# A change to a kernel

A Trainium2 kernel in raw Bass. Each change is traced through the code before it is run; then its result is given, and at the end why.

## The inputs

From the reference program:

~~~python
D_MODEL = 1024
BATCH = 1
SEQ = 1024
DEPTH = 2
DEC_BATCH = 1
DEC_SEQ = 32
PAST_LEN = 128
CHUNK = 64
N_MIXERS = 2
N_LAYERS_A = (DEPTH + 1) // 2
N_LAYERS_B = DEPTH // 2
A_HEADS = 16
A_HEAD_DIM = D_MODEL // A_HEADS
A_KV_HEADS = 4
A_GROUP = A_HEADS // A_KV_HEADS
IDX_HEADS = 8
IDX_DIM = 64
TOPK_MAX = 256
A_QBLOCK = CHUNK
A_Q_COLS = A_HEADS * A_HEAD_DIM
A_KV_COLS = A_KV_HEADS * A_HEAD_DIM
IDX_Q_COLS = IDX_HEADS * IDX_DIM
A_SPLITS = (A_Q_COLS, A_Q_COLS + A_KV_COLS, A_Q_COLS + 2 * A_KV_COLS,
            A_Q_COLS + 2 * A_KV_COLS + IDX_Q_COLS, A_Q_COLS + 2 * A_KV_COLS + IDX_Q_COLS + IDX_DIM)
A_IN_COLS = A_SPLITS[-1] + IDX_HEADS
IDX_SCALE = IDX_DIM ** -0.5 * IDX_HEADS ** -0.5
B_HEADS = 8
B_HEAD_DIM = D_MODEL // (2 * B_HEADS)
B_QBLOCK = 128
B_IN_COLS = 3 * B_HEADS * 2 * B_HEAD_DIM
D_FF = -(-8 * D_MODEL // (3 * 256)) * 256
PLE_DIM = 256
ALPHA = (2 * DEPTH) ** 0.25
BETA = (8 * DEPTH) ** -0.25
LN_EPS = 1e-5
_drawn_inputs = setup_inputs
def setup_inputs(seed: int = 0) -> dict:
    key = jax.random.key(seed)
    ks = jax.random.split(key, 24)
    n = jax.random.normal
    f32 = jnp.float32
    return {
        'x_prompt': n(ks[0], (BATCH, SEQ, D_MODEL), f32),
        'x_sample': n(ks[1], (DEC_BATCH, DEC_SEQ, D_MODEL), f32),
        'cache_a_k': n(ks[2], (N_LAYERS_A, DEC_BATCH, PAST_LEN, A_KV_HEADS, A_HEAD_DIM), f32),
        'cache_a_v': n(ks[3], (N_LAYERS_A, DEC_BATCH, PAST_LEN, A_KV_HEADS, A_HEAD_DIM), f32),
        'cache_a_kidx': n(ks[4], (N_LAYERS_A, DEC_BATCH, PAST_LEN, IDX_DIM), f32),
        'cache_b_k': n(ks[5], (N_LAYERS_B, DEC_BATCH, PAST_LEN, B_HEADS, 2 * B_HEAD_DIM), f32),
        'cache_b_v': n(ks[6], (N_LAYERS_B, DEC_BATCH, PAST_LEN, B_HEADS, 2 * B_HEAD_DIM), f32),
        'p_prompt': n(ks[7], (DEPTH, BATCH, SEQ, PLE_DIM), f32),
        'p_sample': n(ks[8], (DEPTH, DEC_BATCH, DEC_SEQ, PLE_DIM), f32),
        'a_w_in': n(ks[9], (N_LAYERS_A, D_MODEL, A_IN_COLS), f32) * D_MODEL ** -0.5,
        'a_w_out': n(ks[10], (N_LAYERS_A, A_Q_COLS, D_MODEL), f32) * (A_Q_COLS ** -0.5 * BETA),
        'b_w_in': n(ks[11], (N_LAYERS_B, D_MODEL, B_IN_COLS), f32) * D_MODEL ** -0.5,
        'b_lambda': n(ks[12], (N_LAYERS_B, 4, B_HEAD_DIM), f32) * 0.1,
        'b_subln': 1.0 + 0.02 * n(ks[13], (N_LAYERS_B, 2 * B_HEAD_DIM), f32),
        'b_w_out': n(ks[14], (N_LAYERS_B, 2 * B_HEADS * B_HEAD_DIM, D_MODEL), f32) * ((2 * B_HEADS * B_HEAD_DIM) ** -0.5 * BETA),
        'ffn_w13': n(ks[15], (DEPTH, D_MODEL, 2 * D_FF), f32) * D_MODEL ** -0.5,
        'ffn_w2': n(ks[16], (DEPTH, D_FF, D_MODEL), f32) * (D_FF ** -0.5 * BETA),
        'ple_w_proj': n(ks[17], (DEPTH, PLE_DIM, D_MODEL), f32) * (PLE_DIM ** -0.5 * BETA),
        'ple_w_gate': n(ks[18], (DEPTH, D_MODEL, D_MODEL), f32) * D_MODEL ** -0.5,
        'ln_gain': 1.0 + 0.02 * n(ks[19], (DEPTH, 2, D_MODEL), f32),
        'ln_bias': 0.02 * n(ks[20], (DEPTH, 2, D_MODEL), f32),
    }
def setup_inputs(seed=0):
    import zlib
    import numpy as np
    out = dict(_drawn_inputs(seed))
    spreads = {}
    factors = {}
    for name, (base, spread) in spreads.items():
        noise = np.random.default_rng([zlib.crc32(name.encode()), seed]).standard_normal(out[name].shape)
        drawn = base * np.exp(spread * noise) if base else spread * noise
        out[name] = __import__('jax').numpy.asarray(drawn.astype(out[name].dtype))
    for name, factor in factors.items():
        out[name] = (out[name] * factor).astype(out[name].dtype)
    return out
~~~

## The kernel

This version passes the check below. Parts that the changes do not touch are left out, as marked.

~~~python
import itertools
import math
from contextlib import ExitStack
import concourse.bass as bass
from concourse import mybir
ALU = mybir.AluOpType
ACT = mybir.ActivationFunctionType
F32 = mybir.dt.float32
F32R = mybir.dt.float32r
BF16, I16, I32 = mybir.dt.bfloat16, mybir.dt.int16, mybir.dt.int32
P = 128
D = 1024
KC = D // P
SEQ, NEW, PAST = 1024, 32, 128
TOK = SEQ + NEW
PIECES = 3
SLOTS = 6
TP = TOK // PIECES
QT = SEQ // P
SAMPLE = QT
CHUNK = 64
KV = 4
IDXH, IDXD = 8, 64
TOPK, TOPK_SAMPLE = 256, (PAST + NEW) // 4
BH = 8
# ... lines 26 to 35 left out
LOWEST = -3.4e38
# ... lines 37 to 42 left out
KEYCOLS = TOK + PAST
VBLK = QT + 2
VNEW, VCACHE = QT, QT + 1
def keys_of(tile):
    return P * (tile + 1) if tile < QT else PAST + NEW
def bias_at(tile):
    return P * tile * (tile + 1) // 2
def logit_parts(tile):
    if tile == SAMPLE:
        return [(0, P, TOK), (P, NEW, SEQ)]
    L = keys_of(tile)
# ... lines 54 to 74 left out
def load_unit(c, sp, phase, i, u, parts, kc):
    s, n = turn(phase, i, u)
    sp.wait_ge(c.split[s], 2 * n + 2)
    for dst, src in parts:
        sp.dma_start(dst(c.w_raw[s][:, 0:kc]), src).then_inc(c.loaded[s], 32 // len(parts))
def whole(t):
    return t
def split_unit(c, pool, phase, i, u, kc):
# ... lines 83 to 87 left out
    nc.gpsimd.tensor_tensor(c.w_hi[s][:, 0:kc], c.w_raw[s][:, 0:kc], zero, ALU.add).then_inc(c.split[s], 1)
# ... lines 89 to 115 left out
def bank(c, b, n=512):
    return c.psum[:, 512 * b:512 * b + n]
A_BLOCKS = {"keys": 19072, "vals": 28544, "v_col": 38944, "rows": 43168, "small": 47264, "shared": 47776}
def load_index(c):
# ... lines 120 to 151 left out
    def sync(sp):
        def x_tile(t):
            src = c.x_rows[tokens(t), :] if t < QT else c.dram["x_sample"][0]
            sp.dma_start(nat[0:rows(t), t], src).then_inc(s_x[GROUP[t]], 16)
# ... lines 156 to 174 left out
        sp.dma_start(lam[:, :], c.dram["b_lambda"].rearrange("l a d -> l (a d)").to_broadcast([P, 256])).then_inc(s_par, 16)
# ... lines 176 to 184 left out
    def pool(g):
        nc.gpsimd.memset(c.zeros[:, :], 0.0).then_inc(s_c, 1)
        nc.gpsimd.memset(c.ident[:, :], 0.0).then_inc(s_c, 1)
# ... lines 188 to 197 left out
    def tensor(pe):
# ... lines 199 to 235 left out
        nc.tensor.transpose(bank(c, 6)[:, 0:66], par[:, :], c.ident[0:66, 0:66]).then_inc(s_t, 1)
        pe.wait_ge(s_ca, 16)
        nc.tensor.transpose(c.psum[0:64, 512 * 7 + 256:512 * 7 + 256 + P], cache[:, :], c.ident[:, :]).then_inc(s_nt, 1)
# ... lines 239 to 249 left out
    def scalar(act):
        def x_high(t):
            for b in (0, 1):
                act.wait_ge(s_t, 2 * t + b + 1)
                nc.scalar.activation(c.x_hi[:, 4 * b:4 * b + 4, tokens(t)], half_bank(t, b), ACT.Copy).then_inc(s_hi, 1)
        def drain(u, t):
            await_piece(c, act, "index", 0, u, t, s_p, u)
            b = 3 * (u % 2) + t
            if u != KIW:
                nc.scalar.activation(qi[:, query_unit(u), piece(t)], bank(c, b, TP), ACT.Copy).then_inc(s_q, 1)
            else:
                nc.scalar.activation(kw[:, piece(t)], c.psum[0:72, 512 * b:512 * b + TP], ACT.Copy).then_inc(s_kw, 1)
# ... lines 262 to 273 left out
        for m in (0, 1):
            nc.scalar.activation(ki[64 * m:64 * m + 64, TOK:KEYCOLS], c.psum[0:64, 512 * 7 + 256:512 * 7 + 256 + P],
                                 ACT.Copy).then_inc(s_kc, 1)
# ... lines 277 to 279 left out
        nc.scalar.activation(lsum[:, 2:4], lsum[:, 0:2], ACT.Exp).then_inc(s_l, 1)
    def vector(v):
# ... lines 282 to 291 left out
        nc.vector.scalar_tensor_tensor(out=c.dist[:, :], in0=c.dist[:, :], scalar=-1.0, in1=c.dist[:, :],
                                       op0=ALU.mult, op1=ALU.max).then_inc(s_c, 1)
        v.wait_ge(s_par, 80)
        for m in (0, 1):
            nc.vector.tensor_tensor_reduce(lamp[:, :], lam[:, P * m:P * m + 64], lam[:, P * m + 64:P * m + P],
                                           1.0, 0.0, ALU.mult, ALU.add, lsum[:, m:m + 1]).then_inc(s_l, 1)
# ... lines 298 to 301 left out
        nc.vector.tensor_scalar(c.rms_gain[:, :], c.params[:, 64:65], 1.0 - LAMBDA_INIT, None,
                                ALU.mult).then_inc(s_lo, 1)
# ... lines 304 to 310 left out
        nc.vector.tensor_copy(kw_nat[0:NEW, 8, :], c.psum[0:NEW, 512 * 7 + 72:512 * 7 + 144]).then_inc(s_nat, 1)
        v.wait_ge(s_nat, 3)
        nc.vector.tensor_scalar(c.idx_w[:, 0:QT, :], kw_nat[:, 0:QT, 64:72], IDX_SCALE, None, ALU.mult).then_inc(s_nat, 1)
        nc.vector.tensor_scalar(c.idx_w[0:NEW, QT, :], kw_nat[0:NEW, QT, 64:72], IDX_SCALE, None,
                                ALU.mult).then_inc(s_nat, 1)
# ... lines 316 to 318 left out
        nc.vector.tensor_scalar(c.neg_lam[:, :], c.neg_lam[:, :], -LAMBDA_INIT, None, ALU.add).then_inc(s_l, 1)
# ... lines 320 to 336 left out
def mixer_a(c):
    nc = c.nc
    name = "attnA"
    keys = c.at("keysA", [P, 2, KEYCOLS], F32, A_BLOCKS["keys"])
    vals = c.at("valsA", [P, VBLK, KV, 65], F32, A_BLOCKS["vals"])
    v_col = c.at("v_colA", [P, TOK], F32, A_BLOCKS["v_col"])
    kc_nat = c.at("k_cacheA", [P, 256], F32, A_BLOCKS["v_col"] + 4 * 800)
    o_nat = c.at("o_natA", [P, 2, 2, 2, 64], F32, A_BLOCKS["v_col"])
    k_rows = c.at("k_rowsA", [P, 2, 4, P], F32, A_BLOCKS["rows"])
    tie = c.at("tieA", [P, SEQ], BF16, A_BLOCKS["rows"])
    rank = c.at("rankA", [P, SEQ], I16, A_BLOCKS["rows"] + 2048)
    small = A_BLOCKS["small"]
# ... lines 349 to 355 left out
    above, top8, lowest, inverse = column("above"), column("top8", n=8), column("lowest", n=6), column("inverse", n=8)
    bits = level[:, :].bitcast(I32)
    bound = c.psum[:, 512:518]
    level_bits = c.psum[:, 520:526].bitcast(I32)
    assert small <= A_BLOCKS["shared"]
    sh = A_BLOCKS["shared"]
    o_flat = c.o_col[:, :, :].rearrange("p k t -> p (k t)")
    relu = [o_flat[:, 5 * TOK + 1024 * j:5 * TOK + 1024 * j + 1024].rearrange("p (m k) -> p m k", m=2) for j in range(3)]
    junk = {t: c.at(f"junk{t}", [P, keys_of(t)], BF16, sh + 2048 * (t - 2)) for t in range(2, QT)}
    prob = c.at("probA", [P, 3, 2, SEQ], F32, sh)
    pt = c.at("ptA", [P, 4, 4, P], F32, sh + 24576)
    queries = c.o_col
    S = lambda n: c.sem(n + "A")
    s_dot, s_relu, s_acc, s_top = c.sem("dots"), c.sem("relu_done"), c.sem("scores_added"), c.sem("top_steps")
    s_level, s_signs, s_flip, s_mask = S("level_set"), S("signs_counted"), S("scores_flipped"), S("mask_steps")
    s_piece, s_drained, s_rt, s_rows = S("pieces"), S("pieces_read"), S("rows_transposed"), S("rows_read")
    s_ones, s_cache, s_kout, s_vout = S("ones_set"), S("cache_loaded"), [S("k_rows_stored0"), S("k_rows_stored1")], S("v_rows_stored")
# ... lines 373 to 378 stand in the diff
                  (2, 1, 2): (1, 2), (3, 0, 2): (2, 0), (3, 1, 2): (2, 1), (3, 2, 2): (2, 2), (5, 0, 2): (4, 0),
                  (5, 1, 2): (4, 1), (5, 2, 2): (4, 2)}
    row_order = list(ROWS_AFTER.values())
    subs = [(n, t, part) for n in range(12) for t in range(PIECES) for part in range(3)]
    cells = [(t, ch, part) for t in (7, 6, 5, 4, 3, 2, SAMPLE) for ch in range(4)
             for part in range(2 if 4 <= t < SAMPLE else 1)]
    sub_after = {x: n for n, x in enumerate((*range(1, 32, 3), *range(32, len(cells), 2)))}
    FIRST = len(sub_after)
# ... lines 387 to 392 left out
    reader_of = [max([p + 1 for p in range(q) if bank_of[p] == bank_of[q]], default=0) for q in range(36)]
    piece_bank = lambda q: bank(c, bank_of[q], TP)
    BETWEEN = 3
    between = subs[FIRST:FIRST + BETWEEN]
    in_pass = lambda b: subs[FIRST + BETWEEN + (LEFT - BETWEEN) * b // 31:FIRST + BETWEEN + (LEFT - BETWEEN) * (b + 1) // 31]
    ON_ACT = (6, 7)
    ON_DVE = (2, 3, 4, 5)
# ... lines 400 to 406 stand in the diff
        at = P * (QT - 1 - t) if t < QT else SEQ - 2 * P
        return c.dist[:, at:at + keys_of(t)] if t < QT else c.dist[0:NEW, at:at + PAST + NEW]
    def height(t):
        return P if t < QT else NEW
    def key_parts(t):
        if t == SAMPLE:
            return [(0, P, TOK), (P, NEW, SEQ)]
        L = keys_of(t)
        return [(a, min(512, L - a), a) for a in range(0, L, 512)]
    def parts_of(t):
        return 2 if 4 <= t < SAMPLE else 1
    def cell_keys(x):
        t, _, part = cells[x]
        if t == SAMPLE:
            return PAST + NEW, [(0, P, TOK), (P, NEW, SEQ)]
        size = min(512, keys_of(t) - 512 * part)
        return size, [(0, size, 512 * part)]
    def cell_bank(x, m, n, a, size):
# ... lines 425 to 430 stand in the diff
    def groups(t):
        b = first_blocks(t)
        return [b[j:j + 4] for j in range(0, len(b), 4)]
    def turns(g):
        gs = groups(g // 8)
        return [(m, j) for m in (0, 1) for j in range(len(gs))]
    turns_before, act_before, dve_before = [0], [0], [0]
    for g in range(STEPS):
# ... lines 439 to 448 left out
    def sync(sp):
        def weights(n):
            kind, x = UNITS[n]
            if kind == "Q":
                c2, h = x // 4, x % 4
                at = 512 * c2 + 64 * h
# ... lines 455 to 460 left out
        def k_out(x, r):
# ... lines 462 to 464 left out
            if r < 2:
                dst = c.dram["new_a_k_prompt"][0, 0, 512 * r:512 * r + 512, cols].rearrange("(t p) h d -> p t (h d)", p=P)
                sp.dma_start(dst, k_rows[:, k % 2]).then_inc(s_kout[k % 2], 16)
            else:
                dst = c.dram["new_a_k_sample"][0, 0, :, cols].rearrange("s h d -> s (h d)")
                sp.dma_start(dst, k_rows[0:NEW, k % 2, 0]).then_inc(s_kout[k % 2], 16)
        c.inputs_read(sp)
        sp.dma_start(kc_nat[:, :], c.dram["cache_a_k"][0, 0].rearrange("s h d -> s (h d)")).then_inc(s_cache, 16)
        sp.dma_start(vals[:, VCACHE, :, 0:64], c.dram["cache_a_v"][0, 0]).then_inc(s_cache, 16)
# ... lines 474 to 482 left out
        for kv in range(KV):
            sp.dma_start(c.dram["new_a_v_prompt"][0, 0].rearrange("(t p) h d -> p t h d", p=P)[:, :, kv, :],
                         vals[:, 0:QT, kv, 0:64]).then_inc(s_vout, 16)
        sp.dma_start(c.dram["new_a_v_sample"][0, 0], vals[0:NEW, VNEW, :, 0:64]).then_inc(s_vout, 16)
# ... lines 487 to 492 left out
    def tensor(pe):
# ... lines 494 to 524 left out
        def turn_rows(n, r):
# ... lines 526 to 530 left out
            b = bank(c, 7)
            for j, t in enumerate(row_tiles(r)):
                cols = height(t)
                src = keys[:, x, P * t:P * t + cols] if kind == "K" else v_col[:, P * t:P * t + cols]
                mm = nc.tensor.transpose(b[0:cols, P * j:P * j + P], src, c.ident[:, :])
            if kind == "K" and r == 2:
                pe.wait_ge(s_cache, 32)
                mm = nc.tensor.transpose(b[:, P:2 * P], kc_nat[:, P * x:P * x + P], c.ident[:, :])
# ... lines 539 to 568 stand in the diff
            else:
                pe.wait_ge(s_cpv, dve_before[g] + k // 2 + 1)
            grp = g // 2
# ... lines 572 to 590 stand in the diff
                c.keys_ready(pe, x)
            dots(x)
            if x == min(sub_after):
                c.banks_read(pe)
            if x in sub_after:
                project(*subs[sub_after[x]])
        for sub in subs[FIRST:FIRST + LEFT]:
            project(*sub)
# ... lines 599 to 601 left out
        for g in range(STEPS + 3):
            n = len(turns(g - 2)) if 2 <= g < STEPS + 2 else 0
# ... lines 604 to 607 left out
            if g < STEPS:
# ... lines 609 to 617 left out
    def scalar(act):
        def drain(n, t):
# ... lines 620 to 622 left out
            src = piece_bank(q)
            if kind == "K":
                ins = nc.scalar.activation(keys[:, x, piece(t)], src, ACT.Copy)
            elif kind == "V":
                ins = nc.scalar.activation(v_col[:, piece(t)], src, ACT.Copy)
            else:
                c2, h = x // 4, x % 4
                ins = nc.scalar.activation(queries[:, 4 * c2 + 2 * (h % 2) + h // 2, piece(t)], src, ACT.Copy,
                                           scale=c.q_scale[:, x:x + 1])
            ins.then_inc(s_drained, 1)
        def rows(n, r):
# ... lines 634 to 637 left out
            if kind == "K":
# ... lines 639 to 641 left out
                if r < 2:
                    ins = nc.scalar.activation(k_rows[:, s % 2], b.rearrange("p (t d) -> p t d", t=4), ACT.Copy)
                else:
                    nc.scalar.activation(keys[:, x, TOK:KEYCOLS], b[:, P:2 * P], ACT.Copy)
                    ins = nc.scalar.activation(k_rows[0:NEW, s % 2, 0], b[0:NEW, 0:P], ACT.Copy)
            elif r < 2:
                ins = nc.scalar.activation(vals[:, 4 * r:4 * r + 4, 2 * x:2 * x + 2, 0:64],
                                           b.rearrange("p (t h d) -> p t h d", t=4, h=2), ACT.Copy)
            else:
                ins = nc.scalar.activation(vals[0:NEW, VNEW, 2 * x:2 * x + 2, 0:64],
                                           b[0:NEW, 0:P].rearrange("p (h d) -> p h d", h=2), ACT.Copy)
            ins.then_inc(s_rows, 1)
        def after(sub):
            n, t, part = sub
            if part == 2:
                drain(n, t)
            if sub in ROWS_AFTER:
# ... lines 659 to 668 stand in the diff
            act.wait_ge(s_tr, turns_before[g] + k + 1)
            if g:
# ... lines 671 to 688 stand in the diff
            act.wait_ge(s_dot, 2 * x + 2)
            if x >= 3:
                act.wait_ge(s_acc, 2 * x - 4)
            src = cell_bank(x, 0, n, 0, 1024).rearrange("p (m k) -> p m k", m=2)
            nc.scalar.activation(relu[x % 3][0:n, :, 0:size], src[:, :, 0:size], ACT.Relu).then_inc(s_relu, 1)
            if x in sub_after:
                after(subs[sub_after[x]])
        act.wait_ge(s_acc, 2 * len(cells))
        act.wait_ge(s_flip, 1)
        for t in ON_ACT:
            nc.scalar.activation(junk[t][:, :], score(t), ACT.Sign,
# ... lines 700 to 703 left out
        for t in ON_ACT:
            nc.scalar.activation(score(t), score(t), ACT.Copy, scale=sign[:, t - 2:t - 1]).then_inc(s_signs, 1)
        for b in range(31):
# ... lines 707 to 709 left out
            for t in ON_ACT:
                nc.scalar.activation(junk[t][:, :], score(t), ACT.Sign, bias=level[:, t - 2:t - 1],
# ... lines 712 to 714 left out
        for g in range(STEPS + 3):
            n = len(turns(g - 2)) if 2 <= g < STEPS + 2 else 0
            if n:
                copy_turned(g - 2, 0)
            if 1 <= g <= STEPS:
# ... lines 720 to 728 left out
    def vector(v):
        c.constants_set(v)
        nc.vector.memset(vals[:, :, :, 64:65], 1.0).then_inc(s_ones, 1)
        for t in (0, 1):
            nc.vector.tensor_copy(score(t), dist_of(t)).then_inc(s_top, 1)
        v.wait_ge(s_top, 2)
        for t in (0, 1):
            nc.vector.memset(score(t)[0:64, keys_of(t) - CHUNK:keys_of(t)], BIG).then_inc(s_top, 1)
        done = 4
        for x, (t, ch, part) in enumerate(cells):
            n, L, size = height(t), keys_of(t), cell_keys(x)[0]
            sums = score(t)[:, 512 * part:512 * part + size]
            for m in (0, 1):
# ... lines 742 to 744 left out
                weight = c.idx_w[0:n, t, h:h + 1]
                if h == 0:
                    nc.vector.tensor_scalar(sums, relu[x % 3][0:n, 0, 0:size], weight, None, ALU.mult).then_inc(s_acc, 1)
                else:
                    v.wait_ge(s_acc, 2 * x + m - (2 if m == 0 and parts_of(t) == 2 else 0))
                    nc.vector.scalar_tensor_tensor(out=sums, in0=relu[x % 3][0:n, m, 0:size], scalar=weight, in1=sums,
                                                   op0=ALU.mult, op1=ALU.add).then_inc(s_acc, 1)
            if ch == 3 and part == parts_of(t) - 1 and t < QT:
                v.wait_ge(s_acc, 2 * x + 2)
                nc.vector.memset(score(t)[0:64, L - CHUNK:L], BARRED).then_inc(s_flip if t == ON_ACT[0] else s_top, 1)
# ... lines 755 to 771 left out
        nc.vector.tensor_scalar(sign[:, :], above[:, :], 2.0, -1.0, ALU.mult, ALU.add).then_inc(s_flip, 1)
        for t in ranked:
            L, j = keys_of(t), slice(t - 2, t - 1)
            nc.vector.tensor_scalar(wanted[:, j], above[:, j], float(2 * TOPK - 1 - L), float(L - TOPK + 1), ALU.mult,
                                    ALU.add).then_inc(s_top, 1)
            f, o = (2.0, float(L)) if t in ON_ACT else (1.0, 0.0)
            nc.vector.tensor_scalar(bound[:, j], above[:, j], f * (2 * TOPK - 1 - L), f * (L - TOPK + 1) - o, ALU.mult,
                                    ALU.add).then_inc(s_top, 1)
        done += 12
        v.wait_ge(s_flip, 2)
        for t in ON_DVE:
            nc.vector.tensor_scalar(score(t), score(t), sign[:, t - 2:t - 1], None, ALU.mult).then_inc(s_top, 1)
# ... lines 784 to 786 left out
        for b in range(31):
            bit = 30 - b
            for t in ON_DVE:
                nc.vector.tensor_scalar(junk[t][:, :], score(t), level[:, t - 2:t - 1], 0.0, ALU.is_ge,
                                        ALU.add, accum_out=count[:, t - 2:t - 1]).then_inc(s_top, 1)
# ... lines 792 to 796 left out
            nc.vector.tensor_scalar(level_bits[:, :], missed[:, :], 0.0, float(2 ** bit), ALU.is_lt,
                                    ALU.mult).then_inc(s_top, 1)
# ... lines 799 to 803 left out
        nc.vector.tensor_scalar(level[:, ND:6], level[:, ND:6], -1.0, None, ALU.mult).then_inc(s_top, 1)
        v.wait_ge(s_top, done + 1)
        nc.vector.scalar_tensor_tensor(out=level[:, :], in0=level[:, :], scalar=TINY, in1=level[:, :], op0=ALU.is_ge,
                                       op1=ALU.mult).then_inc(s_mask, 1)
# ... lines 808 to 810 left out
        def settle():
# ... lines 812 to 814 left out
            nc.vector.tensor_scalar(above[:, a], level[:, a], 1.25 * 2.0 ** -24, None, ALU.mult).then_inc(s_mask, 1)
            v.wait_ge(s_mask, masks + 1)
            nc.vector.tensor_tensor(above[:, a], above[:, a], level[:, a], ALU.add).then_inc(s_mask, 1)
            masks += 2
            yield
            for t in ON_ACT:
                v.wait_ge(s_mask, masks)
                nc.vector.tensor_scalar(tie[:, 0:keys_of(t)], score(t), above[:, t - 2:t - 1], 0.0, ALU.is_ge,
                                        ALU.add, accum_out=count[:, t - 2:t - 1]).then_inc(s_mask, 1)
# ... lines 824 to 828 left out
            nc.vector.tensor_tensor(above[:, a], above[:, a], missed[:, a], ALU.mult).then_inc(s_mask, 1)
# ... lines 830 to 833 left out
        def masking(t):
# ... lines 835 to 839 left out
            nc.vector.tensor_scalar(y, y, level[:, j:j + 1], sign[:, j:j + 1], ALU.subtract, ALU.mult).then_inc(s_mask, 1)
# ... lines 841 to 843 left out
            nc.vector.tensor_scalar(tied, y, 0.0, 0.0, ALU.is_gt, ALU.add, accum_out=count[:, j:j + 1]).then_inc(s_mask, 1)
# ... lines 845 to 848 left out
            nc.vector.tensor_scalar(count[:, j:j + 1], count[:, j:j + 1], -1.0, float(TOPK), ALU.mult,
                                    ALU.add).then_inc(s_mask, 1)
# ... lines 851 to 853 left out
            nc.vector.tensor_tensor_scan(order, tied, tied, 0.0, ALU.add, ALU.max).then_inc(s_mask, 1)
            masks += 1
            yield
            v.wait_ge(s_mask, masks)
            nc.vector.scalar_tensor_tensor(out=tied, in0=order, scalar=count[:, j:j + 1], in1=tied, op0=ALU.is_gt,
                                           op1=ALU.mult).then_inc(s_mask, 1)
            masks += 1
            yield
            v.wait_ge(s_mask, masks)
            nc.vector.scalar_tensor_tensor(out=tied, in0=y, scalar=0.0, in1=tied, op0=ALU.is_lt,
                                           op1=ALU.add).then_inc(s_mask, 1)
            masks += 1
            yield
            v.wait_ge(s_mask, masks)
            nc.vector.scalar_tensor_tensor(out=y, in0=tied, scalar=BIG, in1=dist_of(t), op0=ALU.mult,
                                           op1=ALU.add).then_inc(s_mask, 1)
            masks += 1
            yield
        def mask_sample():
            nonlocal masks
            y = score(SAMPLE)
            for r in range(TOPK_SAMPLE // 8):
# ... lines 876 to 878 left out
                nc.vector.match_replace(y, top8[0:NEW, :], y, TAKEN).then_inc(s_mask, 1)
                masks += 2
                yield
            v.wait_ge(s_mask, masks)
            nc.vector.tensor_scalar(y, y, TAKEN_BELOW, BIG, ALU.is_ge, ALU.mult).then_inc(s_mask, 1)
            masks += 1
            v.wait_ge(s_mask, masks)
# ... lines 886 to 898 stand in the diff
            v.wait_ge(s_tr, turns_before[g] + k + 1)
            if g:
# ... lines 901 to 920 stand in the diff
            if g % 8 == 0 and g < STEPS:
                t = g // 8
                for _ in later:
                    pass
                if t + 2 <= SAMPLE:
# ... lines 926 to 931 stand in the diff
            if n:
                copy_turned(g - 2, 1)
            if g < STEPS:
                read_logits(g, 0)
            if n > 2:
                copy_turned(g - 2, 3)
            if g < STEPS:
                read_logits(g, 1)
                for _ in itertools.islice(later, 2):
# ... lines 941 to 948 left out
def attention_b(c):
    nc = c.nc
    at = 0
# ... lines 952 to 959 left out
    q_hi, q_lo = place("q_hi", [P, TOK], F32R), place("q_lo", [P, TOK], F32R)
    k_hi, k_lo = place("k_hi", [P, 2, KEYCOLS], F32R), place("k_lo", [P, 2, KEYCOLS], F32R)
    vals = place("vals", [P, 2, VBLK, P], F32)
    col = place("vk_col", [P, TOK], F32)
    k_nat, kc_nat = place("k_nat", [P, 9, P], F32), place("k_cache", [P, P], F32)
    prob, pt = place("prob", [P, 3, 2, SEQ], F32), place("pt", [P, 2, 4, P], F32)
# ... lines 966 to 972 left out
    S = lambda n: c.sem(n + "B")
    s_piece, s_col, s_hi, s_drained = S("pieces"), S("columns_copied"), S("pieces_hi"), S("pieces_read")
    s_rt, s_rows = S("rows_transposed"), S("rows_read")
    s_cache, s_vout, s_kout = S("cache_loaded"), S("v_rows_stored"), S("k_rows_stored")
    s_logit, s_read, s_exp = S("logits"), S("logits_read"), S("exp_done")
    s_rec, s_second, s_norm = S("sums_inverted"), S("second_scaled"), S("probs_ready")
    s_tr, s_pt, s_o, s_oe = S("probs_transposed"), S("probsT_copied"), S("outputs"), S("outputs_read")
# ... lines 980 to 982 left out
    STEPS = BH * (QT + 1)
    V, K, Q = 0, 1, 2
    MAIN = 6
    ROWS = 7
    slope = lambda h: 2.0 ** -(h + 1)
# ... lines 988 to 1021 left out
        at = ((2 * D, D, 0)[u]) + P * h
        load_unit(c, sp, name, *unit(h, u), [(whole, w[:, :, at:at + P])], KC)
    c.first_weights = lambda sp, u: weights(sp, 0, u)
    def sync(sp):
        late.outputs_summed(sp)
        for h in range(BH):
# ... lines 1028 to 1032 left out
            sp.dma_start(vals[:, h % 2, VCACHE, :], columns(c.dram["cache_b_v"], h)).then_inc(s_cache, 16)
# ... lines 1034 to 1036 left out
            sp.dma_start(in_tiles(c.dram["new_b_v_prompt"], h), vals[:, h % 2, 0:QT, :]).then_inc(s_vout, 16)
            sp.dma_start(columns(c.dram["new_b_v_sample"], h), vals[0:NEW, h % 2, VNEW, :]).then_inc(s_vout, 16)
# ... lines 1039 to 1057 left out
    def tensor(pe):
# ... lines 1059 to 1112 left out
        def logits(g):
# ... lines 1114 to 1118 left out
            if g >= 1:
                pe.wait_ge(s_read, 2 * g)
# ... lines 1121 to 1129 left out
        def turn_over(g):
            t = g % 9
            pe.wait_ge(s_norm, g + 1)
            if g >= 1:
                pe.wait_ge(s_oe, g)
            for j, gr in enumerate(groups(t)):
                for x, blk in enumerate(gr):
                    key = P * (4 * j + x)
# ... lines 1138 to 1188 left out
    def scalar(act):
        def project(h, u, t):
            piece_ready(act, h, u, t)
            src = bank(c, piece_bank(h, u, t), TP)
            if u == V:
                nc.scalar.activation(col[:, piece(t)], src, ACT.Copy).then_inc(s_col, 1)
            elif u == K:
                nc.scalar.activation(k_hi[:, h % 2, piece(t)], src, ACT.Copy).then_inc(s_hi, 1)
                nc.scalar.activation(column(h, u)[:, piece(t)], src, ACT.Copy).then_inc(s_col, 1)
            else:
                if h == 0 and t == 0:
                    late.rows_stored(act)
                nc.scalar.activation(q_hi[:, piece(t)], src, ACT.Copy, scale=-0.125 / slope(h)).then_inc(s_hi, 1)
        def rows(h, r):
# ... lines 1203 to 1208 left out
            if r < 2:
                nc.scalar.activation(vals[:, h % 2, 4 * r:4 * r + 4, :], b.rearrange("p (t d) -> p t d", t=4),
                                     ACT.Copy).then_inc(s_rows, 1)
            else:
                nc.scalar.activation(vals[0:NEW, h % 2, VNEW, :], b[0:NEW, 0:P], ACT.Copy).then_inc(s_rows, 1)
# ... lines 1214 to 1218 left out
        def copy_turned(g):
# ... lines 1220 to 1222 left out
            for j, gr in enumerate(groups(t)):
                act.wait_ge(s_tr, groups_before[g] + j + 1)
                b = bank(c, 4 + j).rearrange("p (x q) -> p x q", x=4)
                if t == SAMPLE:
                    nc.scalar.activation(pt[:, 0, 0, :], b[:, 0], ACT.Copy)
                    nc.scalar.activation(pt[0:NEW, 0, 1, :], b[0:NEW, 1], ACT.Copy).then_inc(s_pt, 1)
                else:
                    nc.scalar.activation(pt[:, j, 0:len(gr), :], b[:, 0:len(gr)], ACT.Copy).then_inc(s_pt, 1)
        def exps(g):
            L, sl = keys_of(g % 9), g % 3
            for m in (0, 1):
                act.wait_ge(s_read, 2 * g + m + 1)
                nc.scalar.activation(prob[:, sl, m, 0:L], prob[:, sl, m, 0:L], ACT.Exp, bias=stat[:, sl, m:m + 1],
                                     scale=-1.0, accum_out=stat[:, sl, 2 + m:3 + m]).then_inc(s_exp, 1)
        def take_output(g):
# ... lines 1238 to 1240 left out
            src = bank(c, 4)[P - n:P, 0:P]
# ... lines 1242 to 1277 left out
    def vector(v):
        def project(h, u, t):
# ... lines 1280 to 1282 left out
            src = bank(c, piece_bank(h, u, t), TP)
# ... lines 1284 to 1312 left out
        def read_logits(g):
            h, t = divmod(g, 9)
            L, sl = keys_of(t), g % 3
# ... lines 1316 to 1321 left out
        def normalise(g):
            L, sl = keys_of(g % 9), g % 3
# ... lines 1324 to 1376 left out
def out_norm(c, kind):
    nc = c.nc
    A = kind == "A"
# ... lines 1380 to 1391 left out
    S = lambda n: c.shared_sem("out_" + n)
# ... lines 1393 to 1415 left out
    def sync(sp):
# ... lines 1417 to 1429 left out
        for t in range(T):
# ... lines 1431 to 1434 left out
            if A:
                src = c.x_rows[P * t:P * t + P, :] if t < QT else c.dram["x_sample"][0]
            else:
                src = resid[tokens(t), :]
# ... lines 1439 to 1528 left out
    def scalar(act):
# ... lines 1530 to 1545 left out
        if not A:
            nc.scalar.activation(c.o_ms[:, 0:QT, :], c.o_ms[:, 0:QT, :], ACT.Sqrt, bias=c.eps[:, :], scale=1.0 / P)
            nc.scalar.activation(c.o_ms[0:NEW, QT, :], c.o_ms[0:NEW, QT, :], ACT.Sqrt, bias=c.eps[0:NEW, :],
                                 scale=1.0 / P).then_inc(s_rms, 1)
# ... lines 1550 to 1554 left out
        for t in range(T):
# ... lines 1556 to 1561 left out
            nc.scalar.activation(y[t % 2][0:n, :], y[t % 2][0:n, :], ACT.Identity, bias=coef[0:n, 2:3],
                                 scale=coef[0:n, 1:2]).then_inc(s_n, 1)
# ... lines 1564 to 1630 left out
def ffn_norm(c, layer):
# ... lines 1632 to 1644 left out
    S = lambda n: c.shared_sem("ffn_" + n)
# ... lines 1646 to 1669 left out
    L = PAIRS - 1
    G_BANK, U_BANK, D_BANKS = 6, 7, (2, 3, 7)
    BANKS = (6, 7, 2, 3, 4, 5, 0, 1)
    def at(b, n=512):
        return bank(c, BANKS[b], n)
# ... lines 1675 to 1696 left out
        before = (None, 0, 1, 2, 3, None, 4, 5, 6)[t]
# ... lines 1698 to 1763 left out
        late.turn, late.back, late.stats, late.root, late.centered = turn_rows, turn_back, stats, root, centered
# ... lines 1765 to 1783 left out
    def sync(sp):
# ... lines 1785 to 1802 left out
        for t in range(T):
# ... lines 1804 to 1806 left out
            if last_one:
                dst = c.dram["y_prompt"][0, tokens(t), :] if t < QT else c.dram["y_sample"][0]
            else:
                dst = c.x1[tokens(t), :]
# ... lines 1811 to 2192 left out
def program(nc, drams):
    with ExitStack() as ctx:
# ... lines 2195 to 2197 left out
        c.sem = lambda n: ctx.enter_context(nc.semaphore(n))
# ... lines 2199 to 2204 left out
        def sb(n, shape, dt=F32):
            return ctx.enter_context(nc.sbuf_tensor(n, shape, dt))
        c.x_rows = c.dram["x_prompt"].rearrange("b t d -> (b t) d")
        c.psum = ctx.enter_context(nc.psum_tensor("psum", [P, 8 * 512], F32))
        c.x_hi, c.x_lo = sb("x_hi", [P, KC, TOK], F32R), sb("x_lo", [P, KC, TOK], F32R)
        c.o_col = sb("o_col", [P, KC, TOK])
# ... lines 2211 to 2213 left out
        c.zeros, c.ident = sb("zeros", [P, 1]), sb("ident", [P, P])
# ... lines 2215 to 2218 left out
        c.end = nc.sbuf_usable_end
        c.base = (nc.sbuf_base + 63) // 64 * 64
        arena = sb("arena", [P, (c.end - c.base) // 4 - 16])
        c.at = lambda n, shape, dt, off: nc.alloc_sbuf_tensor_at(n, shape, dt, offset=c.base + off)
# ... lines 2223 to 2232 left out
        c.bias = c.at("bias", [P, bias_cols], F32, 0)
# ... lines 2234 to 2238 left out
        c.x1 = nc.dram_tensor("x1_rows", [TOK, D], F32, kind="Internal").ap()
# ... lines 2240 to 2296 left out
~~~

## The check

Each version is built for the chip and then run in the instruction-level simulator with its race detector on. The run must end, and the outputs must be finite and agree with the reference within bounds. A version can fail by a data race, a semaphore race, a deadlock, NaN or inf, wrong values, a read of memory that it has not written, or a refusal by the build. The simulator fills memory that was never written with NaN and refuses most reads of bytes that still belong to an earlier tile.

## Change 1, to the kernel above

~~~diff
--- before.py
+++ after.py
@@ -373,6 +373,7 @@
     s_logit, s_read, s_exp = S("logits"), S("logits_read"), S("exp_done")
     s_tr, s_cpa, s_cpv, s_pv = S("probs_transposed"), S("probsT_act"), S("probsT_dve"), S("outputs")
     s_inv, s_norm, s_ot, s_oe = S("sums_inverted"), S("outputs_scaled"), S("outputs_turned"), S("outputs_read")
+    s_stack = S("sample_stacked")
     w = c.dram["a_w_in"][0].rearrange("(k p) n -> p k n", p=P)
     UNITS = [("K", 0), ("K", 1), ("V", 0), ("Q", 0), ("V", 1)] + [("Q", n) for n in range(1, 8)]
     ROWS_AFTER = {(1, 0, 2): (0, 0), (1, 1, 2): (0, 1), (1, 2, 2): (0, 2), (2, 0, 2): (1, 0), (2, 1, 0): (1, 1),
@@ -400,7 +401,10 @@
     NA, ND = len(ON_ACT), len(ON_DVE)
     ranked = list(range(2, QT))
     slope = lambda c2, m, h: 2.0 ** (-(4 * (2 * c2 + m) + h + 1) / 2)
-    STEPS = 9 * 8
+    STEPS = 8 * QT + 2
+    WIDE = PAST + NEW
+    o_twice = c.at("o_twiceA", [P, KV, 2, 64], F32, A_BLOCKS["v_col"])
+    stacked = c.at("stackedA", [P, KV, WIDE], F32, 0)
     def score(t):
         return c.bias[:, bias_at(t):bias_at(t) + keys_of(t)] if t < QT else c.bias[0:NEW, bias_at(t):bias_at(t) + PAST + NEW]
     def dist_of(t):
@@ -425,6 +429,8 @@
         at = 512 * (2 * (x % 3) + m) + a
         return c.psum[0:n, at:at + size]
     def heads(g):
+        if g >= 8 * QT:
+            return SAMPLE, g - 8 * QT, 0, 0
         t, p = divmod(g, 8)
         c2, j, i = p // 4, p // 2 % 2, p % 2
         return t, c2, j, i
@@ -539,30 +545,32 @@
             mm.then_inc(s_rt, 1)
         def logits(g):
             t, c2, j, i = heads(g)
-            q, n = P * t, height(t)
+            q = P * t
             if g >= 1:
                 pe.wait_ge(s_read, 2 * g)
             parts = key_parts(t)
             for a, size, key in parts:
                 for m in (0, 1):
                     rows = slice(64 * m, 64 * m + 64)
-                    mm = nc.tensor.matmul(c.psum[0:n, 1024 * m + a:1024 * m + a + size],
-                                          queries[rows, 4 * c2 + 2 * i + j, q:q + n], keys[rows, c2, key:key + size],
-                                          start=True, stop=True)
+                    if t == SAMPLE:
+                        asked = queries[rows, 4 * c2:4 * c2 + 4, q:q + NEW]
+                    else:
+                        asked = queries[rows, 4 * c2 + 2 * i + j, q:q + P]
+                    mm = nc.tensor.matmul(c.psum[:, 1024 * m + a:1024 * m + a + size], asked,
+                                          keys[rows, c2, key:key + size], start=True, stop=True)
                     if a == parts[-1][0]:
                         mm.then_inc(s_logit, 1)
         def turn_over(g, k):
-            t, n = g // 8, height(g // 8)
+            t = g // 8
             m, j = turns(g)[k]
             pe.wait_ge(s_exp, 2 * g + m + 1)
             for x, blk in enumerate(groups(t)[j]):
                 key, size = P * (4 * j + x), NEW if blk == VNEW else P
-                mm = nc.tensor.transpose(bank(c, 4 + k % 2)[0:size, P * x:P * x + n], prob[0:n, g % 3, m, key:key + size],
-                                         c.ident[0:n, 0:n])
+                mm = nc.tensor.transpose(bank(c, 4 + k % 2)[0:size, P * x:P * x + P], prob[:, g % 3, m, key:key + size],
+                                         c.ident[:, :])
             mm.then_inc(s_tr, 1)
         def multiply(g, k):
             t, c2, jj, i = heads(g)
-            n = height(t)
             m, j = turns(g)[k]
             if k % 2 == 0:
                 pe.wait_ge(s_cpa, act_before[g] + k // 2 + 1)
@@ -572,19 +580,18 @@
             if i == 0 and k == 0 and grp >= 2:
                 pe.wait_ge(s_oe, grp - 1)
             gs = groups(t)
-            at = 512 * (6 + grp % 2) + 65 * (2 * m + i)
+            at = 512 * (6 + grp % 2) + 65 * (2 * c2 + m if t == SAMPLE else 2 * m + i)
             for x, blk in enumerate(gs[j]):
                 size = NEW if blk == VNEW else P
-                mm = nc.tensor.matmul(c.psum[0:n, at:at + 65], pt[0:size, k, x, 0:n], vals[0:size, blk, 2 * c2 + m, :],
+                mm = nc.tensor.matmul(c.psum[:, at:at + 65], pt[0:size, k, x, :], vals[0:size, blk, 2 * c2 + m, :],
                                       start=(j == 0 and x == 0), stop=(j == len(gs) - 1 and x == len(gs[j]) - 1))
             mm.then_inc(s_pv, 1)
         def turn_outputs(grp):
-            t = grp // 4
-            n = height(t)
             pe.wait_ge(s_norm, grp + 1)
-            for m in (0, 1):
-                mm = nc.tensor.transpose(bank(c, 6 + grp % 2)[:, P * m:P * m + n],
-                                         o_nat[0:n, grp % 2, m].rearrange("p i d -> p (i d)"), c.ident[0:n, 0:n])
+            for m in range(KV if grp == 4 * QT else 2):
+                src = o_twice[:, m] if grp == 4 * QT else o_nat[:, grp % 2, m]
+                mm = nc.tensor.transpose(bank(c, 6 + grp % 2)[:, P * m:P * m + P], src.rearrange("p i d -> p (i d)"),
+                                         c.ident[:, :])
             mm.then_inc(s_ot, 1)
         for x in range(len(cells)):
             if x < 2:
@@ -659,10 +666,10 @@
                 rows(*ROWS_AFTER[sub])
         def exps(g, m):
             t = g // 8
-            L, n, sl = keys_of(t), height(t), g % 3
+            L, sl = keys_of(t), g % 3
             act.wait_ge(s_read, 2 * g + m + 1)
-            nc.scalar.activation(prob[0:n, sl, m, 0:L], prob[0:n, sl, m, 0:L], ACT.Exp,
-                                 bias=lowest[0:n, 2 * sl + m:2 * sl + m + 1], scale=-1.0).then_inc(s_exp, 1)
+            nc.scalar.activation(prob[:, sl, m, 0:L], prob[:, sl, m, 0:L], ACT.Exp,
+                                 bias=lowest[:, 2 * sl + m:2 * sl + m + 1], scale=-1.0).then_inc(s_exp, 1)
         def copy_turned(g, k):
             t = g // 8
             m, j = turns(g)[k]
@@ -671,18 +678,23 @@
                 act.wait_ge(s_pv, buffer_read(g, k))
             b = bank(c, 4 + k % 2).rearrange("p (x q) -> p x q", x=4)
             if t == SAMPLE:
-                nc.scalar.activation(pt[:, k, 0, 0:NEW], b[:, 0, 0:NEW], ACT.Copy)
-                nc.scalar.activation(pt[0:NEW, k, 1, 0:NEW], b[0:NEW, 1, 0:NEW], ACT.Copy).then_inc(s_cpa, 1)
+                nc.scalar.activation(pt[:, k, 0, :], b[:, 0], ACT.Copy)
+                nc.scalar.activation(pt[0:NEW, k, 1, :], b[0:NEW, 1], ACT.Copy).then_inc(s_cpa, 1)
             else:
                 e = len(groups(t)[j])
                 nc.scalar.activation(pt[:, k, 0:e, :], b[:, 0:e], ACT.Copy).then_inc(s_cpa, 1)
         def take_output(grp):
             t = grp // 4
             c2, j = grp // 2 % 2, grp % 2
-            n = height(t)
             act.wait_ge(s_ot, grp + 1)
-            src = bank(c, 6 + grp % 2, 2 * P).rearrange("p (m q) -> p m q", m=2)[:, :, 0:n]
-            dst = c.o_col[:, 4 * c2:4 * c2 + 4, P * t:P * t + n].rearrange("p (m j) q -> p m j q", j=2)[:, :, j]
+            if t == SAMPLE:
+                src = bank(c, 6 + grp % 2).rearrange("p (v i j q) -> p v i j q", v=KV, i=2, j=2)
+                dst = c.o_col[:, :, SEQ:TOK].rearrange("p (v j) q -> p v j q", j=2)
+                nc.scalar.activation(dst[0:64], src[0:64, :, 0], ACT.Copy)
+                nc.scalar.activation(dst[64:P], src[64:P, :, 1], ACT.Copy).then_inc(s_oe, 1)
+                return
+            src = bank(c, 6 + grp % 2, 2 * P).rearrange("p (m q) -> p m q", m=2)
+            dst = c.o_col[:, 4 * c2:4 * c2 + 4, P * t:P * t + P].rearrange("p (m j) q -> p m j q", j=2)[:, :, j]
             nc.scalar.activation(dst, src, ACT.Copy).then_inc(s_oe, 1)
         for x, (t, ch, part) in enumerate(cells):
             n, size = height(t), cell_keys(x)[0]
@@ -886,13 +898,20 @@
             nc.vector.tensor_tensor(y, y, dist_of(SAMPLE), ALU.add).then_inc(s_mask, 1)
             masks += 1
             yield
+        def stack_sample():
+            for kv in range(KV):
+                for i, j in ((0, 0), (0, 1), (1, 0), (1, 1)):
+                    at = NEW * (2 * i + j)
+                    nc.vector.tensor_scalar(stacked[at:at + NEW, kv], score(SAMPLE), slope(kv // 2, kv % 2, 2 * j + i),
+                                            None, ALU.mult).then_inc(s_stack, 1)
+                    yield
         def read_logits(g, m):
             t, c2, j, i = heads(g)
-            L, n, sl = keys_of(t), height(t), g % 3
+            L, sl = keys_of(t), g % 3
             v.wait_ge(s_logit, 2 * g + 2)
-            nc.vector.tensor_tensor_reduce(prob[0:n, sl, m, 0:L], c.psum[0:n, 1024 * m:1024 * m + L], score(t),
-                                           slope(c2, m, 2 * j + i), -LOWEST, ALU.add, ALU.min,
-                                           lowest[0:n, 2 * sl + m:2 * sl + m + 1]).then_inc(s_read, 1)
+            far, weight = (stacked[:, 2 * c2 + m], 1.0) if t == SAMPLE else (score(t), slope(c2, m, 2 * j + i))
+            nc.vector.tensor_tensor_reduce(prob[:, sl, m, 0:L], c.psum[:, 1024 * m:1024 * m + L], far, weight, -LOWEST,
+                                           ALU.add, ALU.min, lowest[:, 2 * sl + m:2 * sl + m + 1]).then_inc(s_read, 1)
         def copy_turned(g, k):
             t = g // 8
             m, j = turns(g)[k]
@@ -901,20 +920,24 @@
                 v.wait_ge(s_pv, buffer_read(g, k))
             b = bank(c, 4 + k % 2).rearrange("p (x q) -> p x q", x=4)
             if t == SAMPLE:
-                nc.vector.tensor_copy(pt[:, k, 0, 0:NEW], b[:, 0, 0:NEW])
-                nc.vector.tensor_copy(pt[0:NEW, k, 1, 0:NEW], b[0:NEW, 1, 0:NEW]).then_inc(s_cpv, 1)
+                nc.vector.tensor_copy(pt[:, k, 0, :], b[:, 0])
+                nc.vector.tensor_copy(pt[0:NEW, k, 1, :], b[0:NEW, 1]).then_inc(s_cpv, 1)
             else:
                 e = len(groups(t)[j])
                 nc.vector.tensor_copy(pt[:, k, 0:e, :], b[:, 0:e]).then_inc(s_cpv, 1)
         def scale_outputs(grp):
-            n = height(grp // 4)
             v.wait_ge(s_pv, turns_before[2 * grp + 2])
-            o = bank(c, 6 + grp % 2, 260)[0:n].rearrange("p (x d) -> p x d", x=4)
-            inv = inverse[0:n, 4 * (grp % 2):4 * (grp % 2) + 4].rearrange("p (x a) -> p x a", a=1)
+            o = bank(c, 6 + grp % 2, 260).rearrange("p (x d) -> p x d", x=4)
+            inv = inverse[:, 4 * (grp % 2):4 * (grp % 2) + 4].rearrange("p (x a) -> p x a", a=1)
             nc.vector.reciprocal(inv, o[:, :, 64:65]).then_inc(s_inv, 1)
             v.wait_ge(s_inv, grp + 1)
-            nc.vector.tensor_tensor(o_nat[0:n, grp % 2].rearrange("p m i d -> p (m i) d"), o[:, :, 0:64],
-                                    inv.to_broadcast([n, 4, 64]), ALU.mult).then_inc(s_norm, 1)
+            if grp == 4 * QT:
+                nc.vector.tensor_tensor(o_twice[:, :, 0], o[:, :, 0:64], inv.to_broadcast([P, 4, 64]), ALU.mult)
+                nc.vector.tensor_tensor(o_twice[:, :, 1], o[:, :, 0:64], inv.to_broadcast([P, 4, 64]),
+                                        ALU.mult).then_inc(s_norm, 1)
+            else:
+                nc.vector.tensor_tensor(o_nat[:, grp % 2].rearrange("p m i d -> p (m i) d"), o[:, :, 0:64],
+                                        inv.to_broadcast([P, 4, 64]), ALU.mult).then_inc(s_norm, 1)
         c.kidx_stored(v)
         later = ()
         for g in range(STEPS + 3):
@@ -926,6 +949,10 @@
                     later = itertools.chain(masking(t + 2) if t + 2 < QT else mask_sample(), settle() if t == 2 else ())
                 if t >= 2:
                     v.wait_ge(s_mask, masks)
+                if t == QT - 1:
+                    later = stack_sample()
+                if t == SAMPLE:
+                    v.wait_ge(s_stack, 4 * KV)
             n = len(turns(g - 2)) if 2 <= g < STEPS + 2 else 0
             if g >= 4 and g % 2 == 0:
                 scale_outputs((g - 4) // 2)
~~~

### Trace

**Step 1: the hunks in order.**
- A new semaphore `s_stack` is created.
- `STEPS` goes from 72 to 66. `WIDE` = 160. `o_twice` is 512 floats per partition at the v_col block, and `stacked` is 640 floats at offset 0.
- `heads` maps g = 64, 65 to (SAMPLE, 0, 0, 0) and (SAMPLE, 1, 0, 0).
- In `tensor`, sample logits take four query slots at once. Transposes and multiplies use 128 columns. The output column becomes `65 * (2 * c2 + m)`, and group 32 turns four blocks of `o_twice`.
- In `scalar`, `exps` and the copies go to full height, and `take_output` gains a sample branch with two copies.
- In `vector`, `stack_sample` is added and `read_logits` chooses `far, weight`. The copies go to full height, `scale_outputs` gains a group 32 branch, and the loop schedules stacking at tile 7 and waits `s_stack` at tile 8.

**Step 2: do the counts still meet?** Output groups pair steps, so groups run from 0 to 32, and 4 * QT = 32 is the sample's. In the vector loop g runs from 0 to 68. `scale_outputs((g - 4) // 2)` reaches 0 at g = 4, 26 at g = 56 and 32 at g = 68. Group 32 needs `s_pv` at `turns_before[66]`, the total. `g // 8` is 8 for both 64 and 65. In `multiply`, i is 0 for both, so the wait `s_oe` >= 31 is issued twice, which is harmless. The counts agree.

**Step 3: is `stacked` written over live bias?** Offset 0 is where `c.bias` starts. Tile 0 occupies columns 0 to 127, tile 1 128 to 383, and tile 2 384 to 767, so 640 columns cover tiles 0, 1 and part of 2. Their last reads are in steps up to 23, while stacking starts at step 56. Vector step 56 is past waits on `s_logit`, which PE raises only after `pe.wait_ge(s_read, 2 * g)`, so the old reads have completed. Whether a later phase preloads into that space is in lines left out.

**Step 4: is the mask finished, and are all 16 pieces made?** At g = 48, t = 6, `later` becomes `mask_sample()`. At g = 56 `for _ in later` drains it and `v.wait_ge(s_mask, masks)` waits for completion. Then `later = stack_sample()`. Each step takes at most two items, and at g = 64 the drain takes any rest before `v.wait_ge(s_stack, 4 * KV)`, which is 16. Every `stacked` row is therefore written before its first read. Each write is a one-input `tensor_scalar` from partitions 0 to 31 into 32 partitions starting at 0, 32, 64 or 96. Only its output quadrant differs, so the two-input quadrant hazard does not apply.

**Step 5: sample query order.** The drain puts head h at `4 * c2 + 2 * (h % 2) + h // 2`. With h = 2j + i that is slot 4 * c2 + 2i + j. The stationary operand `queries[rows, 4 * c2:4 * c2 + 4, q:q + NEW]` has 4 x 32 = 128 columns, so head (i, j) lands in partitions 32 * (2i + j). `stack_sample` uses `NEW * (2 * i + j)` and `slope(kv // 2, kv % 2, 2 * j + i)`. The row order and slope index agree.

**Step 6: PV and the turn.** For one sample block pair, `turns` gives k = 0, 1. Columns are 0 and 65 for g = 64, then 130 and 195 for g = 65, all in bank 6 and ending at 260. Each accumulation closes before the next `start=True`, so the bank-wide clearing of written bits harms no open sum, as the Trainium skill's PSUM page describes it. The pt rows for VNEW are 0:32, written by the second copy; the matmul reads `pt[0:size, k, x, :]` with size 32.

**Step 7: does `o_twice` overwrite an unread `o_nat`?** Both cover the same 2048 bytes, so groups 30 and 31 must have been turned. Group 30 is covered by `s_oe` >= 31 before multiply 64. Group 31 has no such wait; it relies on `turn_outputs(31)` preceding the last multiply on PE. The PE lines that place that call are left out. If it follows the vector's timing it comes at g = 66, ahead of multiply(65) at g = 67, and the skill's TensorE page says matmuls complete in program order. No fault is shown here.

**Step 8: take_output.** Bank 6 holds v blocks of 128 columns ordered (i j q). Both row halves of each turned block carry d, since `o_twice` holds two copies. The lower half takes i = 0 and the upper i = 1. The destination slot 2v + j equals 4 * c2 + 2m + j, which matches the original layout. The second copy carries `s_oe`, behind the first on the in-order ACT queue. The queries in these slots were read by logits 64 and 65 before.

**Step 9: what does the weight in `read_logits` multiply?** The instruction is `tensor_tensor_reduce(out, psum, far, weight, -LOWEST, ALU.add, ALU.min, ...)`. For prompt tiles `far` is the raw `score(t)` and weight is the slope. For the sample `far` is slope x score and weight is 1.0.

Attention B shows the convention: its query drain uses `scale=-0.125 / slope(h)`, which makes sense where a scale multiplies the sum (logit + distance). In mixer A the drain is `scale=c.q_scale[:, x:x + 1]`, a per-partition column for each unit x. A plain -0.125 would need no table. The halves of the partitions are m = 0 and 1, whose slopes differ, so a table by (partition, unit) fits -0.125 / slope. The line that fills `q_scale` is left out, so this is an inference.

**Step 10: numbers under that reading.** For prompt step 0 the sum is (-0.125 qk / s + dist) x s = -0.125 qk + s dist, as needed by `exps` with `scale=-1.0`. For sample rows it becomes (-0.125 qk / s + s dist) x 1.0. The drain covers `piece(t)`, and piece 2 (tokens 768 to 1151) includes the sample's 1024 to 1151, so its queries carry the same q_scale. No hunk touches the drain or `q_scale`. The slopes run from 2^-0.5 to 2^-8, so the logits come out 1.4 to 256 times too large. The row minimum is still subtracted through `lowest`, so the exponentials stay finite, but the softmax is far too sharp for most heads.

**Step 11: weighing.** Synchronisation closes in steps 2 to 4 and 6, and step 7 leans on an unseen line. The head order closes in steps 5 and 8. The scale in step 9 does not close: the slope is moved onto the distance while the query's apparent division by it stays. That would hit every sample row on every schedule and give finite, wrong sample outputs. The remaining doubt is the unseen `q_scale` line. The forecast is wrong values.

Verdict before the run: it gives wrong values (chance of passing: 27 in 100).

### Result

The version was refused by the build.

~~~text
AssertionError: matmul: the stationary operand (lhsT) lowers to [[8448, 64], [1056, 4], [1, 32]], which must be a [K, M] pattern with exactly one free dimension (got 3 dims including the partition dim); slice or rearrange lhsT so its free dims merge (the compiler back end: "RHS AP can only have one free dimension")
  line 2301, in _: compute(pe, 2)
  line 2280, in compute: phase[which](eng)
  line 616, in tensor: logits(g)
  line 559, in logits: mm = nc.tensor.matmul(c.psum[:, 1024 * m + a:1024 * m + a + size], asked,
~~~

## Trying a fix

The message says that the stationary operand lowers to [[8448, 64], [1056, 4], [1, 32]]: 64 rows, then two free dimensions, where one is allowed. They come from `asked = queries[rows, 4 * c2:4 * c2 + 4, q:q + NEW]`: four slots of `o_col` lie TOK = 1056 columns apart, and only 32 columns of each are taken, so they cannot merge into 128. A repair can gather them contiguously before `logits(64)`; dead bias columns behind `stacked` have room, and the gather keeps one wide matmul per key part. Step 9's scale is a second, likely fault: `q_scale` probably divides the query by the slope, while sample rows now get weight 1.0. The drain can give the sample's columns plain -0.125.

~~~diff
--- before.py
+++ after.py
@@ -406,4 +406,5 @@
     o_twice = c.at("o_twiceA", [P, KV, 2, 64], F32, A_BLOCKS["v_col"])
     stacked = c.at("stackedA", [P, KV, WIDE], F32, 0)
+    gathered = c.at("gatheredA", [P, 2, P], F32, 4 * KV * WIDE)
     def score(t):
         return c.bias[:, bias_at(t):bias_at(t) + keys_of(t)] if t < QT else c.bias[0:NEW, bias_at(t):bias_at(t) + PAST + NEW]
@@ -554,5 +555,6 @@
                     rows = slice(64 * m, 64 * m + 64)
                     if t == SAMPLE:
-                        asked = queries[rows, 4 * c2:4 * c2 + 4, q:q + NEW]
+                        pe.wait_ge(s_stack, 2)
+                        asked = gathered[rows, c2, :]
                     else:
                         asked = queries[rows, 4 * c2 + 2 * i + j, q:q + P]
@@ -635,6 +637,9 @@
             else:
                 c2, h = x // 4, x % 4
-                ins = nc.scalar.activation(queries[:, 4 * c2 + 2 * (h % 2) + h // 2, piece(t)], src, ACT.Copy,
+                slot, size = 4 * c2 + 2 * (h % 2) + h // 2, min(TP, SEQ - TP * t)
+                ins = nc.scalar.activation(queries[:, slot, TP * t:TP * t + size], src[:, 0:size], ACT.Copy,
                                            scale=c.q_scale[:, x:x + 1])
+                if size < TP:
+                    ins = nc.scalar.activation(queries[:, slot, SEQ:TOK], src[:, size:TP], ACT.Copy, scale=-0.125)
             ins.then_inc(s_drained, 1)
         def rows(n, r):
@@ -900,4 +905,9 @@
             yield
         def stack_sample():
+            v.wait_ge(s_drained, PIECES * len(UNITS))
+            for c2 in (0, 1):
+                nc.vector.tensor_copy(gathered[:, c2, :].rearrange("p (a q) -> p a q", a=4),
+                                      queries[:, 4 * c2:4 * c2 + 4, SEQ:TOK]).then_inc(s_stack, 1)
+                yield
             for kv in range(KV):
                 for i, j in ((0, 0), (0, 1), (1, 0), (1, 1)):
@@ -953,5 +963,5 @@
                     later = stack_sample()
                 if t == SAMPLE:
-                    v.wait_ge(s_stack, 4 * KV)
+                    v.wait_ge(s_stack, 4 * KV + 2)
             n = len(turns(g - 2)) if 2 <= g < STEPS + 2 else 0
             if g >= 4 and g % 2 == 0:
~~~

The operand becomes 128 adjacent columns. The gather starts in step 56, after all 36 drains, in bias columns 640 to 895, which only tiles 2 and 3 used. PE waits for its two increments; 16 stacking increments make the total 18. The sample's sum becomes -0.125 qk plus slope times distance whatever the table holds. Risks are the unseen order of `turn_outputs(31)` against the `o_twice` write, an unseen preload over dead bias, and the unseen query convention. Chance of passing: 71 in 100.

The patched version passed the check.

The run confirms the gathered operand, which cures the fault for the check; the patched version was not run on a chip. The query convention was a guess at left-out lines, and the new -0.125 drain was not tested apart from the gather, so the second fault is not proven. The patch keeps 66 steps and adds two vector copies and a second ACT copy for each of the eight query units.

## Why change 1 failed

The rule that decides the case is the build's, as its message states it: a stationary operand is a `[K, M]` pattern with exactly one free dimension. Two free dimensions, the inner one of step 1, merge only where the outer step equals the length of the inner run, and a run of `NEW` columns is far shorter than a row of `TOK`. Before the change each matmul indexed one slot, so its columns were one run; the prompt branch still does.

On a chip. The build refuses this version, so no program exists and nothing reaches a chip.

The trace in hindsight. Step 5 went wrong. It counted "4 x 32 = 128 columns" and checked the head order only, taking for granted that a slice over several slots is accepted as a stationary operand. The declaration `sb("o_col", [P, KC, TOK])` gives the steps that decide this.

Step 11 forecast wrong values, but the build refused the version first. Steps 9 and 10 rest on what `q_scale` holds, in a line left out. The failing version never produced values. The passing run shows that -0.125 in the drain with a weight of 1.0 gives right sample outputs; its sample outputs do not show what the table holds, because the patched sample columns no longer read it.

Step 10 has a false range: "piece 2 (tokens 768 to 1151)" should be 704 to 1055, with the sample at 1024 to 1055, since TOK = 1056 and TP = 352. Its conclusion that the drain covers the sample does not change.

To carry over. When a matmul's stationary operand spans more than one free dimension, write out its [step, count] pairs from the declared shape and check that the free dimensions merge into one.
